# A change to a kernel

A Trainium2 kernel in raw Bass. Each change is traced through the code before it is run; then its result is given, and at the end why.

## The inputs

From the reference program:

~~~python
D_MODEL = 1024
BATCH = 1
SEQ = 512
DEPTH = 2
DEC_BATCH = 8
DEC_SEQ = 1
PAST_LEN = 1024
PAGE_SIZE = 128
N_MIXERS = 2
N_NSA_LAYERS = (DEPTH + 1) // 2
N_SSM_LAYERS = DEPTH // 2
N_HEADS = 16
HEAD_DIM = 64
N_KV_HEADS = 4
GROUP = N_HEADS // N_KV_HEADS
CMP_BLOCK = 32
CMP_STRIDE = 16
CMP_RATIO = CMP_BLOCK // CMP_STRIDE
SEL_BLOCK = 64
TOP_N = 16
WINDOW = 512
Q_CHUNK = 64
ROPE_THETA = 10000.0
Q_W = N_HEADS * HEAD_DIM
KV_W = N_KV_HEADS * HEAD_DIM
IN_W = Q_W + 6 * KV_W + 3 * N_HEADS
SSM_GROUP = 16
SSM_GROUPS = D_MODEL // SSM_GROUP
SSM_STATE = 64
D_FF = 4 * D_MODEL
EPS = 1e-6
NEG = -1e30
FORCE = 1e9
kernel_name = 'nsa_s5_hybrid_decoder_step'
~~~

The reference program's inputs, by name, type and shape:

~~~text
x_prompt: float32 [1, 512, 1024]
x_sample: float32 [8, 1, 1024]
cache_kv_cmp: float32 [1, 80, 128, 2, 4, 64]
cache_kv_sel: float32 [1, 80, 128, 2, 4, 64]
cache_kv_win: float32 [1, 8, 512, 2, 4, 64]
state_ssm: float32 [1, 8, 2, 64, 64]
page_table: int32 [8, 8]
norm_g: float32 [2, 4, 1024]
mlp_w1: float32 [2, 1024, 4096]
mlp_w2: float32 [2, 4096, 1024]
nsa_w_in: float32 [1, 1024, 2608]
nsa_w_o: float32 [1, 1024, 1024]
nsa_cmp_w1: float32 [1, 2, 2048, 64]
nsa_cmp_w2: float32 [1, 2, 64, 64]
nsa_cmp_pe: float32 [1, 2, 32, 64]
s5_a_re: float32 [1, 64, 64]
s5_a_im: float32 [1, 64, 64]
s5_log_dt: float32 [1, 64]
s5_b_re: float32 [1, 64, 64, 16]
s5_b_im: float32 [1, 64, 64, 16]
s5_c_re: float32 [1, 64, 16, 64]
s5_c_im: float32 [1, 64, 16, 64]
s5_d: float32 [1, 1024]
s5_w_glu: float32 [1, 1024, 1024]
s5_b_glu: float32 [1, 1024]
~~~

## The kernel

This version passes the check below. Parts that the changes do not touch are left out, as marked.

~~~python
from contextlib import ExitStack, contextmanager
import numpy as np
import concourse.bass as bass
from concourse import mybir
F32 = mybir.dt.float32
I32 = mybir.dt.int32
ACT = mybir.ActivationFunctionType
ALU = mybir.AluOpType
AX = mybir.AxisListType
P = 128
D = 1024
SEQ = 512
NB = 8
T = SEQ + NB
HALF = T // 2
KD = D // P
# ... lines 17 to 19 left out
NH, HD, NKV, GRP = 16, 64, 4, 4
# ... lines 21 to 25 left out
WIN = 512
# ... lines 27 to 36 left out
G, CH, NS = 64, 16, 64
GP = G // 2
L = 8
NCH = SEQ // L
def constants():
# ... lines 42 to 46 left out
    rows = np.zeros((P, QT + 1, 2, half), np.float32)
# ... lines 48 to 82 left out
    def sem(self, name):
        self.sems.append(self.nc.alloc_semaphore(name=name))
        return self.sems[-1]
# ... lines 86 to 93 left out
def stage_inputs(c):
    nc, ps = c.nc, c.psum
    tables, loaded, x_in = c.sem("tables_loaded"), c.sem("const_loaded"), [c.sem(f"x_in{t}") for t in range(QT + 1)]
# ... lines 97 to 99 left out
    with ExitStack() as mine:
# ... lines 101 to 103 left out
        with nc.Block() as block:
            @block.sync
            def _(sp):
                sp.dma_start(c.ident[:], c.dram["c_ident"]).then_inc(loaded, 16)
# ... lines 108 to 125 left out
            def _(pe):
                pe.wait_ge(loaded, 32)
                for i in range(2 * (QT + 1)):
# ... lines 129 to 134 left out
                    for k in range(4):
                        last = nc.tensor.transpose(ps[:, i % 4, k * P:k * P + n],
                                                   xr[0:n, t, (kk * 4 + k) * P:(kk * 4 + k + 1) * P],
                                                   c.ident[0:n, 0:n])
                    last.then_inc(turned, 1)
                nc.tensor.transpose(ps[:, 4, 0:8 * KD], g_rows[:], c.ident[0:8 * KD, 0:8 * KD]).then_inc(turned, 1)
# ... lines 141 to 144 left out
                nc.tensor.transpose(ps[:, 5, 2 * P:2 * P + 2 * KD], d_rows[:], c.ident[0:2 * KD, 0:2 * KD]).then_inc(turned, 1)
            @block.vector
            def _(dve):
                nc.vector.memset(c.ones[:], 1.0 / D).then_inc(preset, 1)
# ... lines 149 to 158 left out
                nc.vector.tensor_copy(c.al[:], ps[:, 5, 0:2 * P].rearrange("p (i x) -> p i x", i=2)[:, :, 0:G + GP]).then_inc(kept, 1)
                nc.vector.tensor_copy(c.cols[:], ps[:, 5, 2 * P:2 * P + 2 * KD]).then_inc(kept, 1)
def rms_parts(c, name, src, sq, rs, src_ready=lambda eng: None):
    nc, ps = c.nc, c.psum
    squared, added, summed, rooted, ready = (c.sem(f"{name}_{x}") for x in ("squared", "added", "summed", "rooted", "ready"))
    rs = rs[:]
    def act_part(act):
# ... lines 166 to 171 left out
        for h in range(2):
            nc.scalar.activation(rs[:, h * HALF:(h + 1) * HALF], ps[:, h, 0:HALF], ACT.Sqrt, bias=c.eps[:]).then_inc(rooted, 1)
# ... lines 174 to 190 left out
def norm_parts(c, name, src, dst, layer, which, sq, rs):
# ... lines 192 to 194 left out
    def dve_part(dve):
        rms_dve(dve)
        for k in range(KD):
            col = (layer * 4 + which) * KD + k
            nc.vector.scalar_tensor_tensor(dst[:, k, :], src[:, k, :], c.g_cols[:, col:col + 1], rs[:],
                                           ALU.mult, ALU.mult).then_inc(done, 1)
# ... lines 201 to 207 left out
def stage_mix_mlp(c, layer, w_mix, x, y, places, first, bias=None, tables=None, outputs=False):
    nc, ps = c.nc, c.psum
    glu = bias is not None
    A_FILLS, U_FILLS, D_FILLS = 2 * MF, 2 * KF, 2 * MF
    U0, D0 = A_FILLS, A_FILLS + U_FILLS
# ... lines 213 to 220 left out
    win, win_out = (c.dram[n][0].rearrange("b t s h d -> b t (s h d)") for n in ("cache_kv_win", "kv_win_sample"))
    filled, down_read = c.sem(f"{name}_bank_filled"), c.sem(f"{name}_down_w_read")
    gelued, mix_kept, gated = c.sem(f"{name}_gelued"), c.sem(f"{name}_mix_kept"), c.sem(f"{name}_gated")
    relued, hid_done, down_kept = c.sem(f"{name}_relued"), c.sem(f"{name}_hidden_done"), c.sem(f"{name}_down_kept")
# ... lines 225 to 231 stand in the diff
    y_turned, y_kept, y_written = c.sem(f"{name}_y_turned"), [c.sem(f"{name}_y_kept_{e}") for e in ("act", "dve")], c.sem(f"{name}_y_written")
    def cols(h):
        return slice(h * HALF, (h + 1) * HALF)
    def gain(which, k):
        at = (layer * 4 + which) * KD + k
# ... lines 237 to 240 left out
    tmp = c.place(f"{name}_tmp", [P, 4, HALF], temps)
    sq, hsq, acc, hacc, rs, hrs = (c.place(f"{name}_{n}", [P, 2, HALF], temps + (4 + 2 * i) * HALF * 4)
                                   for i, n in enumerate(("sq", "hsq", "acc", "hacc", "rs", "hrs")))
# ... lines 244 to 246 left out
    with nc.Block() as block:
        @block.sync
        def _(sp):
            for j in range(1, CHUNKS):
                if j >= 2:
                    p = j - 2
                    g, chunk = divmod(p - 2 - GROUPS_U, NCHUNK)
                    if p < 2 + GROUPS_U:
                        sp.wait_ge(filled, 8 * (p + 1))
                    elif chunk < NCHUNK - 1:
                        sp.wait_ge(down_read, g * (NCHUNK - 1) + chunk + 1)
                    else:
                        sp.wait_ge(filled, D0 + 8 * (g + 1))
# ... lines 260 to 266 left out
                if tables:
                    if j == 1:
                        tables.sp_start(sp)
                    for n in range(2 * j - 4, 2 * j - 2) if 2 <= j < 10 else ():
                        b, half = divmod(n, 2)
                        rows = slice(0, WIN // 2) if half == 0 else slice(WIN // 2, WIN - 1)
                        sp.dma_start(win_out[b, rows], win[b, rows.start + 1:rows.stop + 1]).then_inc(win_moved, 16)
# ... lines 274 to 294 left out
        def _(pe):
            def start_bank(n):
                if 8 <= n < U0 + 8:
                    pe.wait_ge(mix_kept, n - 7)
                elif U0 + 8 <= n < D0 + 8:
                    pe.wait_ge(relued, n - U0 - 7)
                elif n >= D0 + 8:
                    pe.wait_ge(down_kept, n - D0 - 7)
                if n == U0 + 5:
# ... lines 304 to 311 stand in the diff
                h, m = n % 8 // 4, n % 4
                if kk == 0:
                    start_bank(n)
                mm = nc.tensor.matmul(ps[:, n % 8, 0:HALF], w[s][:, k, m * P:(m + 1) * P], src[:, kk, cols(h)],
                                      start=(kk == 0), stop=(kk == last))
                if kk == last:
                    mm.then_inc(filled, 1)
                return mm
# ... lines 320 to 325 stand in the diff
            pe.wait_ge(w_landed[0], 16)
            for h in range(2):
                for k in range(KD):
                    if glu:
# ... lines 330 to 337 stand in the diff
                    for k in range(KD):
# ... lines 339 to 344 stand in the diff
                n0 = U0 + 8 * g
                for h in range(2):
                    if g == 0:
                        for k in range(KD):
                            pe.wait_ge(x_ready, h * KD + k + 1)
                            for m in range(4):
                                product(n0 + h * 4 + m, j % 2, k, x, k, KD - 1)
                            if h == 0 and k == 0:
                                sum_squares("mix", 1)
                            if h == 0 and k == 4:
                                sum_h_squares("mix", 0, 5)
                            if h == 1 and k == 4:
                                pe.wait_ge(relued, 1)
                                sum_h_squares("mix", 1, 0)
# ... lines 359 to 382 left out
            def turn(t, kk, k):
                n = rows_of(t)
                return nc.tensor.transpose(ps[0:n, y_banks[t][kk], k * P:(k + 1) * P],
                                           c.hT[:, kk * 4 + k, t * P:t * P + n], c.ident[:])
# ... lines 387 to 391 left out
            if outputs:
                pe.wait_ge(joined["down"], KD)
                turn_first(0)
# ... lines 395 to 401 stand in the diff
                    if kk == 1:
                        pe.wait_ge(y_kept[0], 3)
                    for k in range(4):
                        pe.wait_ge(joined["down"], KD + kk * 4 + k + 1)
# ... lines 406 to 410 left out
        def _(act):
# ... lines 412 to 415 left out
            def keep(r, n):
                act.wait_ge(filled, (D0 if r == "down" else 0) + n + 1)
                g, h, m = n // 8, n % 8 // 4, n % 4
                dst, bank = y[:, g * 4 + m, cols(h)], ps[:, n % 8, 0:HALF]
                if r == "mix" and glu:
                    if n >= 4:
                        act.wait_ge(gated, n - 3)
                    nc.scalar.activation(tmp[:, n % 4], bank, ACT.Sigmoid, bias=bias[:, g * 4 + m:g * 4 + m + 1]).then_inc(mix_kept, 1)
                    act.wait_ge(gated, n + 1)
                    square(r, n, dst)
                else:
                    square(r, n, bank)
                    nc.scalar.copy(dst, bank).then_inc(mix_kept if r == "mix" else down_kept, 1)
            def root(r, h):
# ... lines 430 to 443 stand in the diff
                for h in range(2):
                    for k in range(KD):
# ... lines 446 to 451 stand in the diff
                feed(r, 0, 0, 3)
                keep(r, 14)
                feed(r, 0, 3, 5)
                keep(r, 15)
                feed(r, 0, 5, 6)
                root(r, 1)
# ... lines 458 to 464 stand in the diff
            feed("mix", 1, 4, 8)
            for n in range(U_FILLS):
                if n == 4:
                    h_root("mix", 1, 0)
# ... lines 469 to 472 left out
            if tables:
                tables.act_vt(act, KD - 1)
                tail("down")
                feed("down", 1, 0, 4)
                h_root("down", 0, 1)
# ... lines 478 to 485 left out
            if outputs:
                for n in range(4):
                    t, kk = n // 2, n % 2
                    act.wait_ge(y_turned, n + 1)
                    nc.scalar.copy(yr[:, t, kk * 512:kk * 512 + 512], ps[:, y_banks[t][kk], :]).then_inc(y_kept[0], 1)
                    if n == 0:
                        root("down", 1)
                for n in range(6):
# ... lines 494 to 497 left out
                    nc.scalar.copy(yr[0:rows_of(t), t, kk * 512:kk * 512 + 512], ps[0:rows_of(t), y_banks[t][kk], :]).then_inc(y_kept[0], 1)
        @block.vector
        def _(dve):
            def add(r, n):
                h = n % 8 // 4
                if r == "mix" and glu:
                    dve.wait_ge(mix_kept, n + 1)
# ... lines 505 to 520 left out
            def join(r, h, s0, s1):
                for s in range(s0, s1):
                    if s < KD:
                        nc.vector.scalar_tensor_tensor(y[:, s, cols(h)], y[:, s, cols(h)], gain(1 if r == "mix" else 3, s), rs[:, h],
                                                       ALU.mult, ALU.mult).then_inc(scaled[r], 1)
                    if 1 <= s <= KD:
# ... lines 527 to 533 stand in the diff
                            nc.vector.tensor_copy(hacc[:, h], hsq[:, k % 2]).then_inc(h_added[r], 1)
                        else:
                            dve.wait_ge(h_added[r], h * KD + k)
                            nc.vector.tensor_add(hacc[:, h], hacc[:, h], hsq[:, k % 2]).then_inc(h_added[r], 1)
            def tail(r):
                last = KD + 3 if r in h_added else KD + 1
                for n in range(13):
                    add(r, n)
                inverse(r, 0)
                join(r, 0, 0, 2)
                add(r, 13)
                join(r, 0, 2, 5)
# ... lines 546 to 554 stand in the diff
            for n in range(U_FILLS):
                if n % 4 == 0 and n < 8:
                    h_inverse("mix", n // 4)
                h = n % 8 // 4
                dve.wait_ge(filled, U0 + n + 1)
                if n >= 4:
                    dve.wait_ge(hid_done, n - 3)
                nc.vector.scalar_tensor_tensor(tmp[:, n % 4], ps[:, n % 8, 0:HALF], 0.0, hrs[:, h], ALU.max, ALU.mult).then_inc(relued, 1)
# ... lines 563 to 566 left out
            tail("down")
            if tables:
                for h in range(2):
                    h_inverse("down", h)
            if outputs:
                dve.wait_ge(y_turned, 9)
                nc.vector.tensor_copy(yr[:, 3, 512:1024], ps[:, y_banks[3][1], :]).then_inc(y_kept[1], 1)
# ... lines 574 to 580 stand in the diff
    nblk = 5
    landed = [c.sem(f"proj_w_landed{s}") for s in range(2)]
    gate_landed, table_landed = c.sem("proj_gate_w_landed"), c.sem("proj_table_landed")
    block_read, filled, freed = c.sem("proj_block_read"), c.sem("proj_bank_filled"), c.sem("proj_bank_freed")
    q_kept, swapped, swap_freed, roped = (c.sem(f"proj_{x}") for x in ("q_kept", "q_swapped", "swap_freed", "q_roped"))
    t1_sem, link, gated, written = c.sem("proj_t1"), c.sem("proj_link"), c.sem("proj_gate_exp"), c.sem("proj_written")
    with ExitStack() as mine:
# ... lines 588 to 594 left out
        with nc.Block() as block:
# ... lines 596 to 618 left out
            def _(pe):
# ... lines 620 to 634 left out
                for j in range(2):
                    pe.wait_ge(landed[j], 16)
                    for m in range(4):
                        for h in range(2):
# ... lines 639 to 643 left out
                            mm.then_inc(filled, 1)
# ... lines 645 to 649 left out
                for b in range(3):
                    pe.wait_ge(landed[b % 2], 16 * (b // 2 + 2))
                    for t in range(QT + 1):
# ... lines 653 to 657 left out
                        mm.then_inc(filled, 1)
# ... lines 659 to 661 left out
                for t in range(QT + 1):
# ... lines 663 to 667 left out
                    mm.then_inc(filled, 1)
                    step += 1
            @block.scalar
            def _(act):
                norm[0](act)
                step = 0
                for m in range(KD):
                    for h in range(2):
                        act.wait_ge(filled, step + 1)
# ... lines 677 to 681 left out
                for b in range(3):
                    for t in range(QT + 1):
                        n = rows_of(t)
                        act.wait_ge(filled, step + 1)
                        nc.scalar.copy(c.kv[0:n, t, b, :], ps[0:n, step % 6, :]).then_inc(freed, 1)
                        step += 1
                for t in range(QT + 1):
                    n = rows_of(t)
                    act.wait_ge(filled, step + 1)
# ... lines 691 to 694 left out
            def _(dve):
                links = 0
                def linked(ins):
                    nonlocal links
                    links += 1
                    ins.then_inc(link, 1)
# ... lines 701 to 753 left out
def compress_first_loads(c, sp):
    for kv in range(2):
        w = c.dram["nsa_cmp_w1"][0, kv].rearrange("(r t d) e -> r d t e", r=2, d=HD)
        for r in range(2):
            for copy in range(2):
                sp.dma_start(c.cmp_w1[copy * HD:(copy + 1) * HD, kv, :, r], w[r]).then_inc(c.cmp_w_ready, 16)
# ... lines 760 to 764 left out
def stage_compress(c):
    nc, ps = c.nc, c.psum
# ... lines 767 to 776 left out
    with ExitStack() as mine:
# ... lines 778 to 786 left out
        def wait_kept(eng, n):
            for e in range(2):
                if (n + 1 - e) // 2 > 0:
                    eng.wait_ge(kept[e], (n + 1 - e) // 2)
        def empty(eng, copy, n):
            i, q, hp = turns[n]
            if n == first[i] + n % 2 and i >= 2:
                eng.wait_ge(summed, i - 1)
            eng.wait_ge(turned, n + 1)
            w = 4 * PAGE // STRIDE
            at = hp * shape_of(i)[0] * w + q * w
            copy(xt[:, i % 2, :, at:at + w], ps[:, n % 3, :].rearrange("p (x t) -> p t x", t=STRIDE)).then_inc(kept[n % 2], 1)
        with nc.Block() as block:
# ... lines 800 to 809 left out
            def _(pe):
                new_keys_pe(pe)
                pe.wait_ge(w_ready, 16 * 13)
                nc.tensor.transpose(ps[0:HD, 7, 0:4 * STRIDE], pe_rows[:], c.ident[0:4 * STRIDE, 0:4 * STRIDE]).then_inc(pe_turned, 1)
# ... lines 814 to 883 left out
            def _(act):
                def finish(i):
# ... lines 886 to 894 left out
                    for z in range(2):
                        bank = ps[HD:P, 3 + i % 2 * 2 + z, 0:2 * nb * per].rearrange("p (a b n) -> p a b n", a=2, b=nb)
                        for b in range(nb):
                            ins = nc.scalar.activation(t[:, z, :, b], bank[:, :, b, 1:1 + nk], ACT.Identity, bias=bias[HD:P, kv:kv + 1])
                    ins.then_inc(shifted, 1)
# ... lines 900 to 911 left out
            def _(dve):
# ... lines 913 to 917 left out
                def copy_out(i):
# ... lines 919 to 921 left out
                    bank = ps[:, 7, :]
                    if kv == 0:
# ... lines 924 to 926 left out
                        else:
                            for half in range(2):
                                for a in range(2):
                                    ins = nc.vector.tensor_copy(c.kcs[half * HD:(half + 1) * HD, a, 2 * u:2 * u + 2, :],
# ... lines 931 to 937 left out
                def add(i):
# ... lines 939 to 941 left out
                    for z in range(2):
                        bank = ps[0:HD, 3 + i % 2 * 2 + z, 0:2 * nb * per].rearrange("p (a b n) -> p a b n", a=2, b=nb)
                        for b in range(nb):
                            ins = nc.vector.tensor_add(t[:, z, :, b], bank[:, :, b, 0:nk], t[:, z, :, b])
# ... lines 946 to 958 left out
def stage_prompt_attention(c):
    nc, ps = c.nc, c.psum
# ... lines 961 to 965 left out
    cleared, v_spread = c.sem("attc_cleared"), c.sem("attc_v_spread")
    c_scored, c_masked, c_least, c_subbed, c_exped, c_link, c_weight, c_scaled, c_turned, c_kept = (
# ... lines 968 to 971 left out
    with ExitStack() as mine:
# ... lines 973 to 990 left out
        with nc.Block() as block:
            @block.tensor
            def _(pe):
                def scores(n):
# ... lines 995 to 997 left out
                    for par in range(2):
                        rows = slice(par * HD, par * HD + HD)
# ... lines 1000 to 1180 left out
            def _(pool):
# ... lines 1182 to 1185 left out
                for w in range(2):
                    rows = slice(w * HD, (w + 1) * HD)
# ... lines 1188 to 1191 left out
def sample_query_parts(c):
    nc, ps = c.nc, c.psum
    cleared, put, gates_out, k_turned = c.sem("sq_cleared"), c.sem("sq_put"), c.sem("sq_gates"), c.sem("sq_k_turned")
# ... lines 1195 to 1201 left out
        for which, src in enumerate((c.qT, c.qrT)):
# ... lines 1203 to 1212 left out
        for which in range(2):
# ... lines 1214 to 1223 left out
def stage_sample_attention(c):
    nc, ps = c.nc, c.psum
# ... lines 1226 to 1234 left out
    with ExitStack() as mine:
# ... lines 1236 to 1254 left out
        def load(eng, n):
# ... lines 1256 to 1263 left out
            for j in range(NPAGE):
                at = b * NPAGE + j
                page = eng.value_load(c.pages[0:1, at:at + 1], min_val=0, max_val=POOL_PAGES - 1)
                rows = sel_pages[bass.ds(page, 1), :, :].rearrange("g t x -> (g t) x")
                eng.dma_start(raw[s][:, j, :], rows[:, cols]).then_inc(landed[kv][s], 16)
            eng.dma_start(raw[s][:, NKC:, :], win[b, :, :, cols]).then_inc(landed[kv][s], 16)
        with nc.Block() as block:
# ... lines 1271 to 1371 left out
            def _(dve):
# ... lines 1373 to 1389 left out
                nc.vector.tensor_scalar(s_cmp[:], s_cmp[:], tot[:, 0:1], None, ALU.mult).then_inc(imp_in, 1)
# ... lines 1391 to 1410 left out
                nc.vector.tensor_scalar(s_cmp[:], s_cmp[:], c.gates_s[:, 0:1], None, ALU.mult).then_inc(a_ready, 1)
# ... lines 1412 to 1425 left out
                for b in range(NB):
                    dve.wait_ge(v_read, 4 * (b // 4 + 1))
                    rows = slice(32 * (b % 4), 32 * (b % 4) + NH)
                    nc.vector.tensor_copy(o_r[rows, b // 4, :], ps[rows, b // 4, 0:KVW]).then_inc(o_rows, 1)
# ... lines 1430 to 1463 left out
QK = GP // KD
XCOLS = NCH + 2 * NB
YCOLS = NCH + NB
LC = L * CH
# ... lines 1468 to 1475 left out
class Chain:
    def __init__(self, c, eng, name):
        self.eng, self.sem, self.n = eng, c.sem(name), 0
    def __call__(self, ins):
        self.n += 1
        ins.then_inc(self.sem, 1)
        self.eng.wait_ge(self.sem, self.n)
class SsmTables:
    def __init__(self, c):
        nc = c.nc
        self.c, at = c, c.place
# ... lines 1487 to 1505 left out
        c.rho = at("rho", [P, GP], 153600)
# ... lines 1507 to 1516 left out
        self.pw_ready, self.c_turned, self.c_kept = c.sem("sd_powers_ready"), c.sem("sd_c_turned"), c.sem("sd_c_kept")
# ... lines 1518 to 1523 left out
    def sp_start(self, sp):
        c, dram = self.c, self.c.dram
        sp.dma_start(self.dtg[:], dram["s5_log_dt"].to_broadcast([P, G])).then_inc(self.dt_loaded, 16)
# ... lines 1527 to 1535 left out
        sp.dma_start(self.scratch_k.rearrange("g c x -> (g c) x").rearrange("(p r) x -> p r x", p=P)[:, :, 0:(L - 1) * CH], self.zeros[:]).then_inc(self.zeros_out, 16)
# ... lines 1537 to 1559 left out
    def pe_c(self, pe):
        c, nc, ps = self.c, self.c.nc, self.c.psum
        pe.wait_ge(self.c_loaded, 64)
        for i in range(2):
            for b in range(2):
                for j in range(4):
                    mm = nc.tensor.transpose(ps[:, 4 + 2 * i + b, j * P:(j + 1) * P], self.crow[:, i, 4 * b + j], c.ident[:])
                mm.then_inc(self.c_turned, 1)
    def pe_tables(self, pe, k):
        c, nc, ps = self.c, self.c.nc, self.c.psum
        s = k % 2
        pe.wait_ge(self.tab_ready, k + 1)
        for q in range(QK):
            for i in range(2):
                for w in range(2):
                    rows = slice(w * NS, (w + 1) * NS)
# ... lines 1576 to 1583 left out
    def act_start(self, act):
        nc, dt = self.c.nc, self.dt
        act.wait_ge(self.dt_loaded, 16)
        for w in range(2):
            half = slice(w * NS, (w + 1) * NS)
            ins = nc.scalar.activation(dt[half, :], self.dtg[half].rearrange("p (q w) -> p w q", w=2)[:, w], ACT.Exp)
        ins.then_inc(self.dt_exp, 1)
# ... lines 1591 to 1594 left out
    def act_c(self, act):
        nc, ps = self.c.nc, self.c.psum
        for i in range(2):
            for b in range(2):
                act.wait_ge(self.c_turned, 2 * i + b + 1)
                for w in range(2):
                    rows = slice(w * NS, (w + 1) * NS)
                    src = ps[rows, 4 + 2 * i + b, :].rearrange("p (q w c) -> p w q c", w=2, c=CH)[:, w]
                    if i == 0:
                        nc.scalar.mul(self.cq[rows, 2, b * 16:(b + 1) * 16], src, -1.0)
                    ins = nc.scalar.copy(self.cq[rows, i, b * 16:(b + 1) * 16], src)
                ins.then_inc(self.c_kept, 1)
    def act_vt(self, act, k):
        nc, ps = self.c.nc, self.c.psum
# ... lines 1609 to 1611 left out
        for i in range(2):
            ins = nc.scalar.copy(self.vts[:, k % 2, i].rearrange("p q x -> p (q x)"), ps[:, 6 + i, :])
        ins.then_inc(self.vt_kept, 1)
    def dve_k(self, dve, k):
        nc, ps = self.c.nc, self.c.psum
# ... lines 1617 to 1620 left out
    def dve_powers(self, dve):
        c, ve = self.c, self.c.nc.vector
# ... lines 1623 to 1662 left out
        t1, t2 = (x[:, 0:4 * GP].rearrange("p (e q) -> p e q", q=GP) for x in self.tmp)
# ... lines 1664 to 1693 left out
        link(ve.tensor_scalar(n1, pw[:, 0, 1], -1.0, None, ALU.add))
        link(ve.tensor_mul(n2, n1, x))
        link(ve.tensor_mul(t, pw[:, 1, 1], y))
        link(ve.tensor_add(n2, n2, t))
        link(ve.tensor_mul(f[:, 0], n2, den))
        link(ve.tensor_mul(n2, pw[:, 1, 1], x))
        link(ve.tensor_mul(t, n1, y))
# ... lines 1701 to 1713 stand in the diff
        link(ve.tensor_mul(t, braw[:, 1], each(1)))
        link(ve.tensor_mul(bq[:, 0], braw[:, 0], each(0)))
        link(ve.tensor_sub(bq[:, 0], bq[:, 0], t))
        link(ve.tensor_mul(t, braw[:, 1], each(0)))
        link(ve.tensor_mul(bq[:, 1], braw[:, 0], each(1)))
        link(ve.tensor_add(bq[:, 1], bq[:, 1], t))
        pool.wait_ge(self.c_kept, 4)
        def product(out, x, i, powers, j, qs, n):
            a = x[:, i, qs].unsqueeze(2).to_broadcast([P, QK, n, CH])
            b = powers[:, j, 0:n, qs].rearrange("p e q -> p q e").unsqueeze(3).to_broadcast([P, QK, n, CH])
# ... lines 1724 to 1749 left out
        for n in range(6):
# ... lines 1751 to 1761 left out
            if n < 5:
                t1, t2 = self.tmp[0][:, 0:GP], self.tmp[1][:, 0:GP]
                link(ve.tensor_mul(t1, src[:, 0], src[:, 0]))
                link(ve.tensor_mul(t2, src[:, 1], src[:, 1]))
                link(ve.tensor_sub(dst[:, 0], t1, t2))
                link(ve.tensor_mul(t1, src[:, 0], src[:, 1]))
                link(ve.tensor_add(dst[:, 1], t1, t1))
        pool.sem_inc(self.rot_ready, 1)
def stage_ssm(c, tables):
    nc, ps, at = c.nc, c.psum, c.place
    dram, rot, m_all, vt_all = c.dram, c.rot, c.m_all, c.vt_all
    s_in, s_turned, s_kept, cleared, ah_ready = (c.sem(f"ss_{x}") for x in ("state_in", "state_turned", "state_kept", "cleared", "ah_ready"))
    u_done, x_turned, z_kept, u_turned, ut_kept = (c.sem(f"ss_{x}") for x in ("u_done", "u_turned", "z_kept", "z_turned", "ut_kept"))
# ... lines 1775 to 1780 stand in the diff
    gs = at("ss_g", [P, 2, 2, QK * NCH], 106496)
    b1 = at("ss_b1", [P, 2, QK * NCH], 110592)
    b2 = at("ss_b2", [P, QK * NCH], 112640)
    fin = at("ss_last", [P, 2, GP], 113664)
    h0 = at("ss_h0", [P, 2, GP, NB], 148992)
    xs = at("ss_xs", [P, 2, GP, NB], 151040)
    z = at("ss_z", [P, 2, 8, L, CH], 153984)
    yz = at("ss_yz", [P, 2, L, QK, 2, CH], 162176)
# ... lines 1789 to 1798 stand in the diff
        return vt_all[:, k].rearrange("p i q x -> p (i q x)")[:, 0:2 * QK * (YCOLS + 1)].rearrange("p (i q x) -> p i q x", i=2, q=QK)
    with nc.Block() as block:
        @block.sync
        def _(sp):
            sp.dma_start(srow[:], dram["state_ssm"][0].rearrange("b i (q w) n -> q (b i) (w n)", w=2)).then_inc(s_in, 16)
            for t in range(L):
                sp.dma_start(tz[t * CH:(t + 1) * CH], tables.scratch_k[:, :, (L - 1 - t) * CH:(L - 1 - t) * CH + LC].rearrange("g c x -> c g x")).then_inc(tz_in, 16)
# ... lines 1806 to 1812 left out
        def _(pe):
# ... lines 1814 to 1829 left out
            def states_in(k):
                pe.wait_ge(ut_kept, 2 * k + 2)
                if k >= 2:
                    pe.wait_ge(x_read, k - 1)
                bank = 4 + 2 * (k % 2)
# ... lines 1835 to 1840 left out
            def outputs(k):
                pe.wait_ge(back_done, k + 1)
                bank = 2 * (k % 2)
                if k >= 2:
                    pe.wait_ge(y_kept, 2 * k - 2)
                for q in range(QK):
                    at_ = slice(q * LC, (q + 1) * LC)
# ... lines 1848 to 1850 left out
                    for i in range(2):
                        for w in range(2):
                            rows = slice(w * NS, (w + 1) * NS)
# ... lines 1854 to 1857 left out
            def turn_y(k):
# ... lines 1859 to 1861 left out
                for b in range(2):
                    for t in range(4):
                        mm = nc.tensor.transpose(ps[:, 4 + b, t * YCOLS:(t + 1) * YCOLS], yz[0:YCOLS, k % 2, b * 4 + t].rearrange("p q w c -> p (q w c)"), c.ident[0:YCOLS, 0:YCOLS])
                    mm.then_inc(yt_done, 1)
            def last_states(n):
# ... lines 1867 to 1870 left out
                for j in range(4 if n < 4 else 2):
                    if n < 4:
                        b, i = divmod(n * 4 + j, 2)
                        src = xs[:, i, :, b]
                    else:
# ... lines 1876 to 1890 stand in the diff
                    if n == 3:
                        pe.wait_ge(s_kept, 1)
# ... lines 1893 to 1902 stand in the diff
                    last_states(n - 2)
        @block.scalar
        def _(act):
            def keep_z(k):
                for b in range(2):
# ... lines 1908 to 1910 left out
                    nc.scalar.copy(z[0:XCOLS, k % 2, :, b * 4:b * 4 + 4].rearrange("p g t c -> p t g c"),
                                   ps[0:XCOLS, b, :].rearrange("p (t g c) -> p t g c", t=4, c=CH)).then_inc(z_kept, 1)
            def keep_ut(k):
# ... lines 1914 to 1927 stand in the diff
                    act.wait_ge(y_done, 2 * k + w + 1)
                    nc.scalar.copy(yz[0:YCOLS, k % 2, :, :, w].rearrange("p t q c -> p q t c"),
                                   ps[0:YCOLS, 2 * (k % 2) + w, :].rearrange("p (q t c) -> p q t c", q=QK, c=CH)).then_inc(y_kept, 1)
                if 2 <= k <= 6:
                    n = k - 2
                    act.wait_ge(st_done, n + 1)
                    dst = orow[:, 4 * n:4 * n + 4, :] if n < 4 else lrow[:]
                    nc.scalar.copy(dst, ps[0:GP, 6 + n % 2, 0:(4 if n < 4 else 2) * P].rearrange("p (j x) -> p j x", x=P)).then_inc(st_kept, 1)
        @block.vector
# ... lines 1937 to 1944 stand in the diff
                nc.vector.scalar_tensor_tensor(xc[:, k, L - 1, NB + NCH:], c.hT[:, k, SEQ:T], c.g_cols[:, col:col + 1], hrs[:, SEQ:T],
                                               ALU.mult, ALU.mult).then_inc(u_done, 1)
            def scan(k):
                bank, qs = 4 + 2 * (k % 2), slice(k * QK, (k + 1) * QK)
                x = ps[:, bank:bank + 2, 0:QK * YCOLS].rearrange("p i (q x) -> p i q x", q=QK)
# ... lines 1950 to 1952 left out
                else:
                    dve.wait_ge(scanned, k)
                for i in range(2):
                    nc.vector.tensor_mul(four(t1[:, i]), x[:, i, :, 0:NCH], rot[:, 0, qs]).then_inc(mixed, 1)
                    nc.vector.tensor_mul(four(t2[:, i]), x[:, 1 - i, :, 0:NCH], rot[:, 1, qs]).then_inc(mixed, 1)
                nc.vector.tensor_add(xs[:, :, qs], xs[:, :, qs], x[:, :, :, NCH:]).then_inc(x_read, 1)
# ... lines 1959 to 1974 stand in the diff
                if k == 0:
                    dve.wait_ge(back_done, KD)
                y = c.xT[:, k, 0:SEQ].rearrange("p (n t) -> p t n", t=L)
                for b in range(2):
                    dve.wait_ge(yt_done, 2 * k + b + 1)
                    out = ps[:, 4 + b, 0:4 * YCOLS].rearrange("p (t x) -> p t x", t=4)
                    if b == 0:
                        nc.vector.scalar_tensor_tensor(c.xT[:, k, SEQ:T], xc[:, k, 0, 0:NB], col, out[:, 0, 0:NB], ALU.mult, ALU.add)
# ... lines 1983 to 1989 stand in the diff
            for k in range(KD):
                skip(k)
        @block.gpsimd
# ... lines 1993 to 2000 stand in the diff
                return c.a1p[:, i].unsqueeze(2).to_broadcast([P, GP, NB])
            ta, tb = (b1[:, i].rearrange("p (q b) -> p q b", b=NB) for i in range(2))
            link(ve.tensor_mul(ta, h0[:, 0], wide(0)))
            link(ve.tensor_mul(tb, h0[:, 1], wide(1)))
            link(ve.tensor_sub(xs[:, 0], ta, tb))
            link(ve.tensor_mul(ta, h0[:, 0], wide(1)))
            link(ve.tensor_mul(tb, h0[:, 1], wide(0)))
            ve.tensor_add(xs[:, 1], ta, tb).then_inc(ah_ready, 1)
            for k in range(KD):
                qs, g, h = slice(k * QK, (k + 1) * QK), gs[:, k % 2], hx(k)
                cos, sin = rot[:, 0, qs].rearrange("p q s -> p (q s)"), rot[:, 1, qs].rearrange("p q s -> p (q s)")
                pool.wait_ge(scanned, k + 1)
# ... lines 2013 to 2023 left out
        c.ident = c.buf("ident", [P, P])
# ... lines 2025 to 2034 left out
        c.ones = c.buf("ones", [P, P])
# ... lines 2036 to 2080 left out
~~~

## The check

Each version is built for the chip and then run in the instruction-level simulator with its race detector on. The run must end, and the outputs must be finite and agree with the reference within bounds. A version can fail by a data race, a semaphore race, a deadlock, NaN or inf, wrong values, a read of memory that it has not written, or a refusal by the build. The simulator fills memory that was never written with NaN and refuses most reads of bytes that still belong to an earlier tile.

## Change 1, to the kernel above

~~~diff
--- before.py
+++ after.py
@@ -225,7 +225,7 @@
     squared, added, summed, rooted, recip, scaled, joined = (
         {r: c.sem(f"{name}_{r}_{s}") for r in ("mix", "down")}
         for s in ("squared", "added", "summed", "rooted", "recip", "scaled", "joined"))
-    x_ready = c.sem(f"{name}_x_ready")
+    x_ready, h_taken = c.sem(f"{name}_x_ready"), c.sem(f"{name}_h_taken")
     h_squared, h_added, h_summed, h_rooted, h_recip = (
         {r: c.sem(f"{name}_{s}_{r}") for r in (("mix", "down") if tables else ("mix",))}
         for s in ("h_squared", "h_added", "h_summed", "h_rooted", "h_recip"))
@@ -304,8 +304,8 @@
                     pe.wait_ge(h_rooted["mix"], 1)
                 if n == U0 + 8:
                     pe.wait_ge(h_rooted["mix"], 2)
-                if tables and 4 <= n < 8:
-                    pe.wait_ge(tables.c_kept, n - 3)
+                if tables and 12 <= n < 16:
+                    pe.wait_ge(tables.c_kept, n - 11)
                 if tables and U0 + 8 <= n < D0 + 8 and n % 8 >= 4:
                     pe.wait_ge(tables.k_kept if n % 8 < 6 else tables.vt_kept, (n - U0) // 8)
             def product(n, s, k, src, kk, last):
@@ -320,6 +320,10 @@
             def sum_squares(r, h):
                 pe.wait_ge(added[r], A_FILLS - 4 * (1 - h))
                 nc.tensor.matmul(ps[:, 4 * h, 0:HALF], c.ones[:], acc[:, h], start=True, stop=True).then_inc(summed[r], 1)
+            def sum_last_squares(bank):
+                for k in range(KD):
+                    pe.wait_ge(h_squared["down"], KD + k + 1)
+                    nc.tensor.matmul(ps[:, bank, 0:HALF], c.ones[:], hsq[:, k % 2], start=(k == 0), stop=(k == KD - 1)).then_inc(h_taken, 1)
             def sum_h_squares(r, h, bank):
                 pe.wait_ge(h_added[r], KD * (h + 1))
                 nc.tensor.matmul(ps[:, bank, 0:HALF], c.ones[:], hacc[:, h], start=True, stop=True).then_inc(h_summed[r], 1)
@@ -330,8 +334,6 @@
                         pe.wait_ge(gelued, h * KD + k + 1)
                     for m in range(4):
                         product(h * 4 + m, 0, k, x, k, KD - 1)
-                if tables and h == 0:
-                    tables.pe_c(pe)
             pe.wait_ge(w_landed[1], 16)
             for h in range(2):
                 for m in range(4):
@@ -339,6 +341,9 @@
                         product(8 + h * 4 + m, 1, k, x, k, KD - 1)
                     if h == 1 and m == 0:
                         sum_squares("mix", 0)
+                if tables and h == 0:
+                    pe.wait_ge(mix_kept, 8)
+                    tables.pe_c(pe)
             for g in range(GROUPS_U):
                 j = 2 + g
                 pe.wait_ge(w_landed[j % 2], 16 * (j // 2 + 1))
@@ -395,7 +400,7 @@
             sum_squares("down", 1)
             if tables:
                 sum_h_squares("down", 0, 1)
-                sum_h_squares("down", 1, 2)
+                sum_last_squares(2)
             if outputs:
                 turn_first(1)
                 for kk in range(2):
@@ -430,14 +435,19 @@
                 act.wait_ge(summed[r], h + 1)
                 nc.scalar.activation(rs[:, h], ps[:, 4 * h, 0:HALF], ACT.Sqrt, bias=c.eps[:]).then_inc(rooted[r], 1)
             def h_root(r, h, bank):
-                act.wait_ge(h_summed[r], h + 1)
+                if r == "down" and h == 1:
+                    act.wait_ge(h_taken, KD)
+                else:
+                    act.wait_ge(h_summed[r], h + 1)
                 nc.scalar.activation(hrs[:, h], ps[:, bank, 0:HALF], ACT.Sqrt, bias=c.eps[:]).then_inc(h_rooted[r], 1)
             def feed(r, h, k0, k1):
                 for k in range(k0, k1):
                     act.wait_ge(joined[r], h * KD + k + 1)
                     if r == "mix":
                         nc.scalar.mul(x[:, k, cols(h)], c.hT[:, k, cols(h)], gain(2, k)).then_inc(x_ready, 1)
-                    if h * KD + k >= 2:
+                    if r == "down" and h == 1 and k >= 2:
+                        act.wait_ge(h_taken, k - 1)
+                    elif h * KD + k >= 2:
                         act.wait_ge(h_added[r], h * KD + k - 1)
                     nc.scalar.activation(hsq[:, k % 2], c.hT[:, k, cols(h)], ACT.Square).then_inc(h_squared[r], 1)
             if glu:
@@ -446,6 +456,8 @@
                         nc.scalar.activation(x[:, k, cols(h)], x[:, k, cols(h)], ACT.Gelu_apprx_tanh).then_inc(gelued, 1)
             def tail(r):
                 for n in range(13):
+                    if tables and r == "mix" and n == 12:
+                        tables.act_c(act)
                     keep(r, n)
                 root(r, 0)
                 keep(r, 13)
@@ -458,7 +470,6 @@
                 feed(r, 0, 6, 8)
             if tables:
                 tables.act_start(act)
-                tables.act_c(act)
             tail("mix")
             feed("mix", 1, 0, 4)
             h_root("mix", 0, 5)
@@ -527,7 +538,7 @@
                         k = s - 1
                         dve.wait_ge(scaled[r], h * KD + k + 1)
                         nc.vector.tensor_add(c.hT[:, k, cols(h)], c.hT[:, k, cols(h)], y[:, k, cols(h)]).then_inc(joined[r], 1)
-                    if s >= 3 and r in h_added:
+                    if s >= 3 and r in h_added and (r, h) != ("down", 1):
                         k = s - 3
                         dve.wait_ge(h_squared[r], h * KD + k + 1)
                         if k == 0:
@@ -546,9 +557,10 @@
                 add(r, 14)
                 join(r, 0, 5, 7)
                 add(r, 15)
-                join(r, 0, 7, last)
+                join(r, 0, 7, 9)
                 inverse(r, 1)
-                join(r, 1, 0, last)
+                join(r, 0, 9, last)
+                join(r, 1, 0, last if r == "mix" else KD + 1)
             if tables:
                 tables.dve_powers(dve)
             tail("mix")
@@ -574,7 +586,7 @@
         if tables:
             @block.gpsimd
             def _(pool):
-                tables.pool(pool, lambda eng: eng.wait_ge(filled, D0))
+                tables.pool(pool, lambda eng: eng.wait_ge(x_ready, 2 * KD), lambda eng: eng.wait_ge(filled, D0))
 def stage_project(c, norm):
     nc, ps = c.nc, c.psum
     w_in = c.dram["nsa_w_in"][0].rearrange("(k p) n -> p k n", p=P)
@@ -1701,13 +1713,14 @@
         link(ve.tensor_sub(n2, n2, t))
         link(ve.tensor_mul(f[:, 1], n2, den))
         dve.sem_inc(self.pw_ready, 1)
-    def pool(self, pool, up_done):
+    def pool(self, pool, mix_done, up_done):
         c, ve = self.c, self.c.nc.gpsimd
         link = Chain(c, pool, "sd_pool_link")
         braw, bq, cq, f, pw, pwr = self.braw, self.bq, self.cq, self.f, self.pw, self.pwr
         ve.memset(self.zeros[:], 0.0).then_inc(self.zeroed, 1)
         pool.wait_ge(self.b_loaded, 64)
         pool.wait_ge(self.pw_ready, 1)
+        mix_done(pool)
         t = self.tmp[0][:, 0:GP * CH].rearrange("p (q c) -> p q c", c=CH)
         def each(i):
             return f[:, i].unsqueeze(2).to_broadcast([P, GP, CH])
@@ -1775,6 +1788,7 @@
     x_done, x_read, added, scanned, back_done = (c.sem(f"ss_{x}") for x in ("x_done", "x_read", "x_turned_added", "scanned", "turned_back"))
     tz_in, y_done, y_kept, yt_done, skipped = (c.sem(f"ss_{x}") for x in ("tz_in", "y_done", "y_kept", "y_turned", "skipped"))
     st_done, st_kept, st_out, link_b, mixed = (c.sem(f"ss_{x}") for x in ("st_done", "st_kept", "st_out", "back_link", "x_mixed"))
+    rt_ready = c.sem("ss_rho_rows_ready")
     ut = at("ut", [P, G, XCOLS], 0)
     tz = at("tz", [P, G, LC], 53248)
     xc = at("xc", [P, KD, L, XCOLS], 86016)
@@ -1789,10 +1803,12 @@
     srow = at("ss_state_rows", [GP, 2 * NB, P], 162176)
     orow = at("ss_out_rows", [GP, 2 * NB, P], 153984)
     lrow = at("ss_last_rows", [GP, 2, P], 110592)
+    rt = at("ss_rho_rows", [P, 2, QK * NCH], 168320)
     t1 = c.causal[:, 0:2 * QK * NCH].rearrange("p (i x) -> p i x", i=2)
     t2 = at("ss_t2", [P, 2, QK * NCH], 170368)
     hrs = c.hrs[:].rearrange("p h t -> p (h t)")
     FROM = NB
+    FEED = 6
     def four(x):
         return x.rearrange("p (q s) -> p q s", q=QK)
     def hx(k):
@@ -1876,15 +1892,17 @@
                         src = fin[:, j, :]
                     mm = nc.tensor.transpose(ps[0:GP, 6 + n % 2, j * P:(j + 1) * P], src, c.ident[:])
                 mm.then_inc(st_done, 1)
-            pe.wait_ge(s_in, 16)
-            for n in range(2 * NB):
-                mm = nc.tensor.transpose(ps[:, 7, n * GP:(n + 1) * GP], srow[:, n, :], c.ident[0:GP, 0:GP])
-            mm.then_inc(s_turned, 1)
+            pe.wait_ge(cleared, 2)
             for n in range(KD + 2):
                 if n < KD:
                     turn_u(n)
                 if 1 <= n <= KD:
                     turn_z(n - 1)
+                if n == 1:
+                    pe.wait_ge(s_in, 16)
+                    for r in range(2 * NB):
+                        mm = nc.tensor.transpose(ps[:, 7, r * GP:(r + 1) * GP], srow[:, r, :], c.ident[0:GP, 0:GP])
+                    mm.then_inc(s_turned, 1)
                 if n >= 2:
                     if n == 2:
                         pe.wait_ge(c.vt_in, 48)
@@ -1893,10 +1911,11 @@
                     states_in(n - 2)
             pe.wait_ge(tz_in, 16 * L)
             pe.wait_ge(c.m_in, 16)
-            pe.wait_ge(x_read, KD)
             for n in range(KD + 1):
                 if n < KD:
                     outputs(n)
+                if n == 1:
+                    pe.wait_ge(x_read, KD)
                 if n >= 1:
                     turn_y(n - 1)
                 if 2 <= n <= 6:
@@ -1914,14 +1933,25 @@
                 for b in range(2):
                     act.wait_ge(u_turned, 2 * k + b + 1)
                     nc.scalar.copy(ut[:, k * 8 + b * 4:k * 8 + b * 4 + 4, :].rearrange("p g x -> p (g x)"), ps[:, 2 + b, 0:4 * XCOLS]).then_inc(ut_kept, 1)
-            act.wait_ge(s_turned, 1)
-            nc.scalar.copy(h0[:], ps[:, 7, :].rearrange("p (b i q) -> p i q b", i=2, q=GP)).then_inc(s_kept, 1)
+            def spread_rho(k):
+                rows = rt[:, k % 2].rearrange("p (q s) -> p q s", q=QK)
+                if k >= 2:
+                    act.wait_ge(scanned, k - 1)
+                else:
+                    nc.scalar.mul(rows[:, :, 0], c.rho[:, 0:QK], 0.0)
+                nc.scalar.copy(rows[:, :, 1:], c.rho[:, k * QK:(k + 1) * QK].unsqueeze(2).to_broadcast([P, QK, NCH - 1])).then_inc(rt_ready, 1)
             for n in range(KD + 1):
                 if n < KD:
                     keep_z(n)
+                if n == 1:
+                    act.wait_ge(s_turned, 1)
+                    nc.scalar.copy(h0[:], ps[:, 7, :].rearrange("p (b i q) -> p i q b", i=2, q=GP)).then_inc(s_kept, 1)
                 if n >= 1:
                     keep_ut(n - 1)
+                    spread_rho(n - 1)
             for k in range(KD):
+                if k == 1:
+                    act.wait_ge(scanned, KD)
                 if k >= 2:
                     act.wait_ge(yt_done, 2 * k - 2)
                 for w in range(2):
@@ -1937,8 +1967,6 @@
         def _(dve):
             def feed(k):
                 col = (4 + 0) * KD + k
-                if k == 0:
-                    dve.wait_ge(cleared, 1)
                 nc.vector.scalar_tensor_tensor(xc[:, k, :, NB:NB + NCH], c.hT[:, k, 0:SEQ].rearrange("p (n t) -> p t n", t=L),
                                                c.g_cols[:, col:col + 1], hrs[:, 0:SEQ].rearrange("p (n t) -> p t n", t=L), ALU.mult, ALU.mult)
                 nc.vector.scalar_tensor_tensor(xc[:, k, 0, 0:NB], c.hT[:, k, SEQ:T], c.g_cols[:, col:col + 1], hrs[:, SEQ:T], ALU.mult, ALU.mult)
@@ -1959,16 +1987,14 @@
                 dve.wait_ge(mixed, 6 * k + 4)
                 nc.vector.tensor_add(t1[:, 0], t1[:, 0], t2[:, 0]).then_inc(mixed, 1)
                 nc.vector.tensor_sub(t1[:, 1], t1[:, 1], t2[:, 1]).then_inc(mixed, 1)
-                if k + 3 < KD:
-                    feed(k + 3)
+                if k + FEED < KD:
+                    feed(k + FEED)
                 if k >= 2:
                     dve.wait_ge(back_done, k - 1)
                 dve.wait_ge(mixed, 6 * k + 6)
+                dve.wait_ge(rt_ready, k + 1)
                 for i in range(2):
-                    for q in range(QK):
-                        at_ = slice(q * NCH, (q + 1) * NCH)
-                        ins = nc.vector.tensor_tensor_scan(gs[:, k % 2, i, at_], c.rho[:, k * QK + q:k * QK + q + 1].to_broadcast([P, NCH]),
-                                                           t1[:, i, at_], 0.0, ALU.mult, ALU.add)
+                    ins = nc.vector.tensor_tensor_scan(gs[:, k % 2, i, :], rt[:, k % 2], t1[:, i, :], 0.0, ALU.mult, ALU.add)
                 ins.then_inc(scanned, 1)
             def skip(k):
                 col = c.cols[:, k:k + 1]
@@ -1983,7 +2009,7 @@
                     ins = nc.vector.scalar_tensor_tensor(y[:, b * 4:b * 4 + 4], xc[:, k, b * 4:b * 4 + 4, NB:NB + NCH], col, out[:, :, NB:],
                                                          ALU.mult, ALU.add)
                 ins.then_inc(skipped, 1)
-            for k in range(3):
+            for k in range(FEED):
                 feed(k)
             for k in range(KD):
                 scan(k)
@@ -1993,8 +2019,8 @@
         def _(pool):
             ve = nc.gpsimd
             link = Chain(c, pool, "ss_pool_link")
-            ve.memset(xc[:, :, :, 0:NB], 0.0)
-            ve.memset(xc[:, :, :, NB + NCH:], 0.0).then_inc(cleared, 1)
+            ve.memset(xc[:, :, 1:, 0:NB], 0.0).then_inc(cleared, 1)
+            ve.memset(xc[:, :, 0:L - 1, NB + NCH:], 0.0).then_inc(cleared, 1)
             pool.wait_ge(s_kept, 1)
             ta, tb = (four(b1[:, i]) for i in range(2))
             def wide(i):
~~~

### Trace

1. Hunks in order.
- The mix/MLP stage gains `h_taken`.
- `start_bank` moves its `tables.c_kept` waits from fills 4..7 to 12..15.
- New `sum_last_squares` (PE, bank 2, reads `hsq`).
- `pe_c` (banks 4..7) moves behind fills 8..11 and gains a wait on `mix_kept` 8.
- The last down sum uses the new function; ACT `h_root` and `feed` wait on `h_taken`.
- `act_c` moves to just before `keep(12)`.
- DVE `join` drops the `hacc` adds for ("down",1) and is re-split around `inverse(r,1)`.
- `tables.pool` first waits for `x_ready` 16.
- SSM: `rt` at 168320, `rt_ready`, `FEED` = 6; split memsets with `cleared` 2 on PE; state rows move to trip 1; the `x_read` wait moves to n == 1; `spread_rho` is new; there is one scan of 256 instead of four of 64.

2. `pe_c`. Fills 0..7 fill banks 0..7 and fills 8..11 fill banks 0..3. `pe.wait_ge(mix_kept, 8)` then says banks 4..7 have been copied, so the transposes overwrite nothing live. Fill 12 (bank 4) waits `c_kept` 1, and fill 15 (bank 7) waits `c_kept` 4. `pe_c` goes 4, 5, 6, 7 in that order, so each bank matches its count.

3. Is there a cycle between `pe_c` and `act_c`? ACT runs `keep(0)`..`keep(11)`, needing `filled` 12, which PE gives before `pe_c`; `mix_kept` 8 comes from `keep(7)`. Then `act_c` waits `c_turned` 1..4 with PE already there. PE then needs `c_kept`, and `keep(12)` follows. `act_start` stays ahead, so the `dt_exp` that it signals does not depend on the move. It closes. Whether `crow` shares bytes with something written in the meantime is in left-out placements.

4. DVE split in `tail`. Before `inverse(r,1)`, `join(r,0,7,9)` takes s = 7 and 8: joined k = 6, 7 and adds k = 4, 5, needing `h_squared` 6. ACT issues `feed(r,0,5,6)` before `root(r,1)`; that feed needs `joined` 6 and `h_added` 4, both given by s <= 6. `root` needs `summed` 2, hence `added` 16, and `add(r,15)` precedes. So `inverse` is reached. Then ACT `feed(r,0,6,8)` needs `joined` 8 and `h_added` 5 and 6, given at s = 7, 8; DVE s = 9, 10 consume squares 7, 8. No cycle. Without `h_added["down"]`, `last` is 9 and `join(r,0,9,9)` is empty, so the output layer's `tail("down")` keeps its old order.

5. Does mix still hold on PE? `sum_h_squares("mix",0,5)` needs `h_added` 8, now after `inverse`, which needs `sum_squares("mix",1)`. PE issues that at k == 0 and the other at k == 4, so the order fits.

6. The last down half. PE matmul k waits `h_squared` 8+k+1 and reads `hsq[:, k % 2]`. On ACT, k = 0 waits `h_added` 7 (DVE has read h = 0, k = 6 from slot 0); k = 1 waits 8. For k = 2, `h_taken` 1 covers matmul 0 on slot 0; for k = 7, `h_taken` 6 covers k = 5 on slot 1. Every slot is protected.

7. Bank 2. The group is eight consecutive matmuls with `start` only at k = 0. By the Trainium skill's PSUM page a first matmul clears the bank's written bits and the rest add, which is what a sum needs, and no other group is issued between. The old content was down fill 10 (output column 6, half 0). ACT copied it before feeding half 1, which waits `joined` 9. The sum of eight 1/D products equals the old `hacc` product. `h_root` waits `h_taken` 8, so the read follows the last matmul. PE reaches this after `sum_h_squares("down",0,1)`, needing `h_added` 8 from step 4. ACT `h_root("down",0,1)` comes after `feed("down",1,0,4)`: k = 3 needs `h_taken` 2, PE needs `h_added` 8, and DVE has it. No cycle. DVE's `join(r,1,0,9)` still gives all eight `joined` counts.

8. Pool's new wait. `x_ready` reaches 16 with ACT `feed("mix",1,4,8)`, ahead of the U loop. U fills first wait for `k_kept` at n = U0+12, after group 0, whose h = 1 pass already consumed `x_ready` 16. `zeros` is still cleared first. The printed lines have no way back; the SP lines in between are left out. The new positional argument matches both signatures.

9. SSM memsets. `feed` writes columns NB:NB+64 of all eight rows, row 0 columns 0:8 and row 7 columns 72:80. The memsets take rows 1..7 columns 0:8 and rows 0..6 columns 72:80. These are disjoint and together complete. PE waits for both, since each adds 1, before the first `turn_u`. `feed` needs no wait on `cleared`.

10. State rows. PE trip 1 writes bank 7 after `turn_z(0)`; ACT trip 1 copies it after `keep_z(1)`, whose `turn_u(1)` comes earlier in PE trip 1. `states_in(1)` uses banks 6, 7 at n = 3, behind `pe.wait_ge(s_kept, 1)`. Closed.

11. `rt` bytes. Size 2·256·4 = 2048, spanning 168320 to 170368. `srow` takes 16·128·4 = 8192 from 162176, ending at 170368, so `rt` lies on rows 12..15 of it. `yz` also takes 8192 from 162176, so `rt` lies inside slot 1 (166272..170368). Two overlaps need closing.

12. `srow`: PE reads it up to `s_turned`; ACT waits `s_turned` in trip 1 before `spread_rho(0)`. Closed. `yz`: ACT k = 0 writes slot 0, ending at 166272, clear of `rt`. For k = 1 `act.wait_ge(scanned, KD)` stands first, so all eight scans have read `rt`. Closed. `t2` begins at 170368, adjacent only.

13. `rt` slots. `spread_rho(k)` for k >= 2 waits `scanned` k-1, so scan k-2 has left that slot. Column 0 of each 64 is zeroed at k = 0, 1 and stays. Columns 1..63 are rewritten; `rt_ready` k+1 gates scan k. The zeroing is on the same strict-FIFO ACT queue ahead of the signalling copy.

14. The single scan. At columns 0, 64, 128, 192 the coefficient is 0, so state = 0·old + t1 = t1, as a fresh scan from 0.0 gives. `gs`, `rt` and `t1` are all [P,256] from partition 0, so the different-quadrant warning does not apply.

15. ACT trip 7: `spread_rho(6)` waits `scanned` 5, i.e. scan 4. That needs `states_in(4)` at PE trip 6, `rt_ready` 5, and `back_done` 3 from pool; `keep_z(7)` already implied PE trip 7. `x_read` is signalled before the `rt_ready` wait, so PE is not held. `feed(6)`, `feed(7)` come in scans 0 and 1, before `turn_u(6)`, `turn_u(7)`. No deadlock.

16. `outputs(0)`, `outputs(1)` now precede `x_read` 8. They write banks 0..3. `states_in(7)` waited `ut_kept` 16, freeing banks 2, 3, and the z copies that it rests on free banks 0, 1. Scans read banks 4..7. `turn_y(0)` (banks 4, 5) and `last_states` (6, 7) come after the wait. `outputs(2)` needs `y_kept` 2 from ACT k = 0, ahead of the `scanned` 8 wait. Closed.

17. Weighing. No printed line leads to a fault. The riskiest access is `rt` over `srow` and `yz` slot 1, closed by `act.wait_ge(s_turned, 1)` and `act.wait_ge(scanned, KD)`. What remains is the unseen placement of `crow` and `cq`, and unseen SP waits. The forecast is a pass.

Verdict before the run: it passes the check (chance of passing: 86 in 100).

### Result

The version passed the check. It also gave the right result on a Trainium2 chip.

## Why change 1 passed

A near version failed with a data race:

~~~text
RaceCondition: Single-core race (core 0)
READ(l0_hrs_8709) without proper synchronization with prior op WRITE(ss_rho_rows_11935) which is Pool instruction #289, but this READ is only synchronized with Pool instructions through #288.
Prior Instruction I-12932 :  PL Memset out=[dt.float32@ss_rho_rows_11935_set:[[512, 128], [1, 512]]] mode=Const constant=0  update:S[ss_cleared]++1
[cut]
~~~

From that version to this one (the hunks that bear on the fault; 2 others are left out):

~~~diff
--- before.py
+++ after.py
@@ -1804,5 +1804,5 @@
     orow = at("ss_out_rows", [GP, 2 * NB, P], 153984)
     lrow = at("ss_last_rows", [GP, 2, P], 110592)
-    rt = at("ss_rho_rows", [P, 2, QK * NCH], 113920)
+    rt = at("ss_rho_rows", [P, 2, QK * NCH], 168320)
     t1 = c.causal[:, 0:2 * QK * NCH].rearrange("p (i x) -> p i x", i=2)
     t2 = at("ss_t2", [P, 2, QK * NCH], 170368)
@@ -1935,10 +1935,10 @@
                     nc.scalar.copy(ut[:, k * 8 + b * 4:k * 8 + b * 4 + 4, :].rearrange("p g x -> p (g x)"), ps[:, 2 + b, 0:4 * XCOLS]).then_inc(ut_kept, 1)
             def spread_rho(k):
-                if k == 0:
-                    act.wait_ge(cleared, 1)
+                rows = rt[:, k % 2].rearrange("p (q s) -> p q s", q=QK)
                 if k >= 2:
                     act.wait_ge(scanned, k - 1)
-                nc.scalar.copy(rt[:, k % 2].rearrange("p (q s) -> p q s", q=QK)[:, :, 1:],
-                               c.rho[:, k * QK:(k + 1) * QK].unsqueeze(2).to_broadcast([P, QK, NCH - 1])).then_inc(rt_ready, 1)
+                else:
+                    nc.scalar.mul(rows[:, :, 0], c.rho[:, 0:QK], 0.0)
+                nc.scalar.copy(rows[:, :, 1:], c.rho[:, k * QK:(k + 1) * QK].unsqueeze(2).to_broadcast([P, QK, NCH - 1])).then_inc(rt_ready, 1)
             for n in range(KD + 1):
                 if n < KD:
@@ -1951,4 +1951,6 @@
                     spread_rho(n - 1)
             for k in range(KD):
+                if k == 1:
+                    act.wait_ge(scanned, KD)
                 if k >= 2:
                     act.wait_ge(yt_done, 2 * k - 2)
@@ -2020,5 +2020,4 @@
             ve = nc.gpsimd
             link = Chain(c, pool, "ss_pool_link")
-            ve.memset(rt[:], 0.0).then_inc(cleared, 1)
             ve.memset(xc[:, :, 1:, 0:NB], 0.0).then_inc(cleared, 1)
             ve.memset(xc[:, :, 0:L - 1, NB + NCH:], 0.0).then_inc(cleared, 1)
~~~

The easiest place to break is the new `rt = at("ss_rho_rows", ...)`, because its bytes are shared with buffers that are still in use. At 168320 it covers 2048 bytes, up to 170368: rows 12..15 of `srow` and part of `yz` slot 1. `act.wait_ge(s_turned, 1)` precedes the first `spread_rho`, so PE has finished with `srow`. `act.wait_ge(scanned, KD)` at k == 1 holds the first write of `yz` slot 1 until every scan has read `rt`.

The near version put `rt` at 113920, where `fin` ends (113664 + 256), and cleared it with `ve.memset(rt[:], 0.0)` as an early Pool instruction of the stage. The message names the pair: that memset's write to `ss_rho_rows` and a read of `l0_hrs`. So at least some of those bytes held the earlier stage's `hrs`. The reader's instruction is cut; it is likely DVE's `feed`, which reads `hrs` and has no wait on `cleared`. Ordering the two would not have saved it, since `feed` still needs the old values up to k = 7 (not run).

The deciding rule comes from the message and the code: bytes may be reused only after their last reader is ordered before the new write. Moving `rt` and zeroing its column 0 on ACT removed the clash.

The trace in hindsight. The forecast was right. Steps 11 to 13 decided it: they recount the bytes of `rt` (168320 to 170368) and close both overlaps with lines on the ACT queue. One slip is in step 1: "`tables.pool` first waits for `x_ready` 16". `mix_done(pool)` comes after the waits on `b_loaded` and `pw_ready`; step 8's conclusion is untouched.

The steps did not ask where `hrs`, still read by `feed`, lies; its `temps` base is left out, and the near version's message shows that it overlapped the 2048 bytes from 113920. Step 3's doubt about `crow` and step 8's about the SP lines rest on left-out lines; the pass settles them for the simulator, and the chip run gave the right result.

To carry over. When a change adds a buffer at a fixed address, list every buffer on those bytes, including ones kept from an earlier stage, and find the wait that puts the last read before the first new write, and the new buffer's last read before the next owner's write.
